# A change to a kernel

A Trainium2 kernel in raw Bass. Each change is traced through the code before it is run; then its result is given, and at the end why.

## The inputs

From the reference program:

~~~python
D_MODEL = 1024
BATCH = 1
SEQ = 1024
DEPTH = 1
DEC_BATCH = 8
DEC_SEQ = 1
PAST_LEN = 2048
PAGE_SIZE = 128
MLA_HEADS = 8
QK_NOPE = 64
QK_ROPE = 32
QK_HEAD = QK_NOPE + QK_ROPE
V_HEAD = 64
Q_LORA = 256
KV_LORA = 256
ROPE_THETA = 10000.0
Q_BLOCK = 128
MLA_SCALE = QK_HEAD ** -0.5
C_CONV = 512
CONV_W = 31
MEM_TOKENS = 256
MEM_HEADS = 4
MEM_HD = 128
MEM_W = MEM_HEADS * MEM_HD
MEM_SCALE = MEM_HD ** -0.5
N_BRANCH = 3
IN_COLS = Q_LORA + KV_LORA + QK_ROPE + 2 * C_CONV + MEM_W + N_BRANCH * D_MODEL
N_EXPERTS = 64
TOP_K = 8
D_EXPERT = 256
D_SHARED = 256
ROUTED_SCALE = 2.5
MOE_BLOCK = 128
EPS = 1e-6
kernel_name = 'mla_conformer_memory_moe_decode_step'
~~~

The reference program's inputs, by name, type and shape:

~~~text
x_prompt: float32 [1, 1024, 1024]
x_sample: float32 [8, 1, 1024]
mem_prompt: float32 [1, 256, 1024]
cache_latent: float32 [1, 160, 128, 256]
cache_krope: float32 [1, 160, 128, 32]
state_conv: float32 [1, 8, 30, 512]
cache_mem_k: float32 [1, 8, 256, 4, 128]
cache_mem_v: float32 [1, 8, 256, 4, 128]
page_table: int32 [8, 16]
g_attn_norm: float32 [1, 1024]
w_in: float32 [1, 1024, 5152]
g_q_lora: float32 [1, 256]
w_uq: float32 [1, 256, 768]
g_q_mla: float32 [1, 96]
g_kv_lora: float32 [1, 256]
w_uk: float32 [1, 256, 8, 64]
w_uv: float32 [1, 256, 8, 64]
g_k_mla: float32 [1, 96]
w_o_mla: float32 [1, 512, 1024]
w_dw: float32 [1, 31, 512]
b_dw: float32 [1, 512]
g_conv_ln: float32 [1, 512]
b_conv_ln: float32 [1, 512]
w_conv_out: float32 [1, 512, 1024]
g_mem_norm: float32 [1, 1024]
w_mem_kv: float32 [1, 1024, 1024]
g_q_mem: float32 [1, 128]
g_k_mem: float32 [1, 128]
w_o_mem: float32 [1, 512, 1024]
w_out: float32 [1, 1024, 1024]
g_ffn_norm: float32 [1, 1024]
w_router: float32 [1, 1024, 64]
b_router: float32 [1, 64]
w_e_gate: float32 [1, 64, 1024, 256]
w_e_up: float32 [1, 64, 1024, 256]
w_e_down: float32 [1, 64, 256, 1024]
w_s_gate: float32 [1, 1024, 256]
w_s_up: float32 [1, 1024, 256]
w_s_down: float32 [1, 256, 1024]
~~~

## The kernel

This version passes the check below. Parts that the changes do not touch are left out, as marked.

~~~python
from contextlib import ExitStack
import numpy as np
import concourse.bass as bass
from concourse import mybir
F32 = mybir.dt.float32
BF16 = mybir.dt.bfloat16
I32 = mybir.dt.int32
ALU = mybir.AluOpType
ACT = mybir.ActivationFunctionType
AX = mybir.AxisListType
P = 128
D = 1024
KD = D // P
SEQ = 1024
NT = SEQ // P
DB = 8
TOK = SEQ + DB
NHEAD, NOPE, ROPE, VH = 8, 64, 32, 64
QH = NOPE + ROPE
LORA = 256
KL = LORA // P
CC = 512
KC = CC // P
CW = 31
HIST = CW - 1
MT = 256
MH, MHD = 4, 128
MW = MH * MHD
PAST = 2048
PAGE = 128
NPAGE = PAST // PAGE
NPHYS = DB * NPAGE + (DB * NPAGE + 3) // 4
NE, TOPK, DE = 64, 8, 256
C_KR = 2 * LORA
C_CONV = C_KR + ROPE
C_QM = C_CONV + 2 * CC
C_GATE = C_QM + MW
EPS = 1e-6
SC_MLA = QH ** -0.5
SC_MEM = MHD ** -0.5
def spread(ap, n, at=1):
    v = ap.unsqueeze(at)
    shape = list(v.shape)
    shape[at] = n
    return v.broadcast_to(shape)
class Core:
    def __init__(self, nc):
        self.nc = nc
        self.stack = ExitStack()
        self.sems = []
    def __enter__(self):
        self.stack.__enter__()
        return self
    def __exit__(self, *a):
        if self.sems and a[0] is None:
            self.nc.clear_and_free_semaphores(self.sems)
            self.nc.all_engine_barrier()
        return self.stack.__exit__(*a)
    def sb(self, name, shape, dt=F32):
        return self.stack.enter_context(self.nc.sbuf_tensor(name, shape, dt))
    def ps(self, name, cols=512, dt=F32):
        return self.stack.enter_context(self.nc.psum_tensor(name, [P, cols], dt))
    def sem(self, name):
        self.sems.append(self.nc.alloc_semaphore(name))
        return self.sems[-1]
    def start_at_one(self, engine, sems, names):
        for name in names.split():
            engine.sem_inc(sems[name], 1)
    def block(self):
        return self.nc.Block()
def stage_constants(nc, a, keep):
    with Core(nc) as c:
        loaded = c.sem("constants_loaded")
        cleared = c.sem("buffers_cleared")
        with c.block() as block:
            @block.sync
            def _(sp):
                sp.dma_start(keep.ident[:, :], a["k_ident"]).then_inc(loaded, 16)
                sp.dma_start(keep.cos[:, :, :], a["k_cos"].rearrange("(t p) c -> p t c", p=P)).then_inc(loaded, 16)
                sp.dma_start(keep.sin[:, :, :], a["k_sin"].rearrange("(t p) c -> p t c", p=P)).then_inc(loaded, 16)
                sp.wait_ge(loaded, 48)
            @block.gpsimd
            def _(pool):
                pool.memset(keep.mhalf[:, :], -0.5).then_inc(cleared, 1)
                pool.wait_ge(cleared, 1)
# ... lines 86 to 91 left out
        hT = c.sb("mem_hT", [P, KD, P])
# ... lines 93 to 98 left out
        kn = c.sb("mem_kn", [P, MH, MHD])
        pT = c.ps("mem_pT", 1024)
        pK = c.ps("mem_pK")
        pV = c.ps("mem_pV")
        x_in, w_in, g_in, next_in = c.sem("mem_x_in"), c.sem("mem_w_in"), c.sem("mem_g_in"), c.sem("mem_next_in")
        squares, mean, rsq = c.sem("mem_squares"), c.sem("mem_mean"), c.sem("mem_rsq")
        h_ready, hT_psum, hT_ready, kv_psum = c.sem("mem_h_ready"), c.sem("mem_hT_psum"), c.sem("mem_hT_ready"), c.sem("mem_kv_psum")
        v_ready, k_scaled, k_ready, kT_psum, kT_ready, stored = (c.sem(n) for n in (
            "mem_v_ready", "mem_k_scaled", "mem_k_ready", "mem_kT_psum", "mem_kT_ready", "mem_stored"))
# ... lines 108 to 129 left out
            def _(act):
                act.wait_ge(x_in, 16)
                for t in range(2):
                    act.activation(junk[:, :], x[:, t, :], ACT.Square, accum_out=ss[:, t:t + 1]).then_inc(squares, 1)
                    act.wait_ge(kv_psum, 2 * t + 2)
                    act.activation(k[:, :], pK[:, :], ACT.Copy).then_inc(squares, 1)
                    act.activation(keep.mv[:, t, :], pV[:, :], ACT.Copy).then_inc(v_ready, 1)
                    act.wait_ge(kT_psum, t + 1)
                    act.activation(keep.mkT[:, :, t * P:(t + 1) * P], pT[:, 0:MW].rearrange("p (h n) -> p h n", h=MH),
                                   ACT.Copy).then_inc(kT_ready, 1)
            @block.gpsimd
            def _(pool):
                for t in range(2):
                    pool.wait_ge(mean, 2 * t + 1)
                    pool.tensor_tensor(rs[:, 0:1], ss[:, 2:3], keep.mhalf[:, 0:1], ALU.pow).then_inc(rsq, 1)
                    pool.wait_ge(mean, 2 * t + 2)
                    pool.tensor_tensor(rs[:, 4:8], ss[:, 4:8], keep.mhalf[:, 0:MH], ALU.pow).then_inc(rsq, 1)
# ... lines 147 to 192 left out
        self.sem, self.base, self.per, self.n = sem, t * per, per, 0
# ... lines 194 to 202 left out
def stage_tokens(nc, a, o, keep):
    SM = 16
    with Core(nc) as c:
        w_lat, w_qm, w_uq, w_uk, w_uv = keep.token_weights
# ... lines 207 to 214 left out
        hT = c.sb("hT_tile", [P, KD, P])
# ... lines 216 to 236 left out
        oT = c.sb("oT_tile", [P, 2, 4 * P])
# ... lines 238 to 246 left out
        pT = c.ps("pT", 1024)
# ... lines 248 to 254 left out
        qn, kn, ckv, kr, qmn = keep.qn, keep.kn, keep.ckv, keep.kr, keep.qmn
# ... lines 256 to 260 left out
        S = {n: c.sem("t_" + n) for n in names}
        LOOPS = range(0, NT - 2, 2)
        VS = 16
        with c.block() as block:
# ... lines 265 to 486 left out
            def _(pe):
                def front(t):
# ... lines 489 to 523 left out
                def attention(t, nk):
# ... lines 525 to 538 left out
                    def scores(i):
                        if i >= 2:
                            pe.wait_ge(S["s_masked"], 1 + NHEAD * t + i - 1)
                        for j in range(0, nk, 4):
                            to = min(j + 4, nk)
# ... lines 544 to 570 left out
                    mm.then_inc(S["moT_psum"], 1)
                for first in LOOPS:
                    with pe.Fori(first, first + 2) as t:
                        front(t)
                        memory(t)
                        attention(t, first + 2)
                for t in (NT - 2, NT - 1):
                    front(t)
# ... lines 579 to 725 stand in the diff
    JH = NPAGE * NHEAD
    MJ = MT // P
    with Core(nc) as c:
        w_uk = c.sb("ws_uk", [P, KL, NHEAD * NOPE])
        w_uv = c.sb("ws_uv", [P, KL, NHEAD * VH])
        w_ukT = c.sb("ws_ukT", [NOPE, NHEAD, KL, P])
        g_k = c.sb("gs_k", [P, QH])
        table = c.sb("pages", [1, DB * NPAGE], I32)
# ... lines 734 to 755 left out
        sq = [c.sb(f"sqs{p}", [P, NHEAD, NOPE]) for p in range(2)]
        ssk = c.sb("ssk", [P, NPAGE, NHEAD])
        sskr = c.sb("sskr", [P, NPAGE])
        half = c.sb("half", [P, JH])
# ... lines 760 to 767 left out
        mkT = c.sb("mkTs", [P, MJ * MH, P])
# ... lines 769 to 776 left out
        pT = c.ps("pTs", 1024)
        pK = [c.ps("pKs0"), c.ps("pKs1")]
        pS, pX, pC, pR = c.ps("pSs"), c.ps("pXs"), c.ps("pCs"), c.ps("pRs")
        S = {n: c.sem("s_" + n) for n in """w_in table_in set_v set_a set_p set_d cleared kr_sq rot_v rot_ready krT_psum krT_ready
# ... lines 781 to 783 left out
        lat_in = [c.sem(f"s_lat_in{p}") for p in range(2)]
        mem_in = [c.sem(f"s_mem_in{p}") for p in range(2)]
        LOADS = 16 * 2 * NPAGE
        with c.block() as block:
            @block.sync
            def _(sp):
                sp.dma_start(table[:, :], a["page_table"].rearrange("(o b) n -> o (b n)", o=1)).then_inc(S["table_in"], 16)
                sp.dma_start(w_uk[:, :, :], a["w_uk"][0].rearrange("(k p) h n -> p k (h n)", p=P)).then_inc(S["w_in"], 16)
                sp.dma_start(w_uv[:, :, :], a["w_uv"][0].rearrange("(k p) h n -> p k (h n)", p=P)).then_inc(S["w_in"], 16)
                sp.dma_start(g_k[:, :], a["g_k_mla"][0].partition_broadcast(P)).then_inc(S["w_in"], 16)
                sp.wait_ge(S["cleared"], 5)
                sp.dma_start(new[0:1, :, 0:LORA], keep.ckv[0:DB, :]).then_inc(S["new_in"], 16)
                sp.wait_ge(S["table_in"], 16)
                with sp.Fori(0, DB // 2) as j:
                    for p in range(2):
                        b = 2 * j + p
                        sp.wait_ge(S["used"], b + 1)
                        for n in range(NPAGE):
                            page = sp.value_load(table[0:1, bass.ds(b * NPAGE + n, 1)], min_val=0, max_val=NPHYS - 1)
                            sp.dma_start(lat[p][:, n, 0:LORA], a["cache_latent"][0][bass.ds(page, 1)].rearrange("o s c -> (o s) c")).then_inc(lat_in[p], 16)
                            sp.dma_start(krp[p][:, n, :], a["cache_krope"][0][bass.ds(page, 1)].rearrange("o s c -> (o s) c")).then_inc(lat_in[p], 16)
                        for dst, name in ((mk, "cache_mem_k"), (mvs, "cache_mem_v")):
                            sp.dma_start(dst[p][:, :, :], a[name][0][bass.ds(b, 1)].rearrange("o (j p) h d -> p (o j) (h d)", p=P)).then_inc(mem_in[p], 16)
            @block.gpsimd
            def _(pool):
                for buf in lat:
                    pool.memset(buf[:, :, LORA:LC], 1.0).then_inc(S["cleared"], 1)
                pool.memset(new[:, :, LORA:LC], 1.0).then_inc(S["cleared"], 1)
                pool.memset(half[:, :], -0.5).then_inc(S["cleared"], 1)
                pool.memset(onesr[:, :], 1.0).then_inc(S["cleared"], 1)
                pool.wait_ge(S["set_v"], 4)
                pool.dma_start(snr[0:1, :, :], sn[:, :]).then_inc(S["set_p"], 16)
                pool.sem_inc(S["used"], 2)
                with pool.Fori(0, DB) as b:
                    for g in range(NG):
                        pool.wait_ge(S["n_ready"], 1 + NG * b + g + 1)
                        if g == 0:
                            pool.wait_ge(S["s_ready"], 1 + 2 * b)
                            pool.sem_inc(S["passed_p"], 1)
                        pool.tensor_tensor(rk[:, 4 * g:4 * g + 4, :], ssk[:, 4 * g:4 * g + 4, :], half[:, 0:4 * NHEAD].rearrange("p (j h) -> p j h", h=NHEAD),
                                           ALU.pow).then_inc(S["r_ready"], 1)
                pool.wait_ge(S["set_p"], 16)
            @block.scalar
            def _(act):
# ... lines 828 to 948 left out
                    v.tensor_tensor(pn[0:1, 0, :], snr[0:1, b, :], mb[0:1, 1, :], ALU.subtract).then_inc(S["centred"], 1)
# ... lines 950 to 968 left out
            def _(pe):
                I = keep.ident
                pe.wait_ge(S["w_in"], 48)
                for half_ in range(2):
                    pe.wait_ge(S["set_a"], half_)
                    for h in range(4):
                        for k in range(KL):
                            at = (h * KL + k) * P
# ... lines 977 to 983 left out
                for i in range(4):
                    for h in range(NHEAD):
                        at = (i * NHEAD + h) * DB
# ... lines 987 to 991 left out
                for k in range(KL):
                    for h in range(NHEAD):
                        at = (k * NHEAD + h) * DB
# ... lines 995 to 1013 left out
                def sequence(j, p, last=False):
# ... lines 1015 to 1017 left out
                    for g in range(NG):
# ... lines 1019 to 1022 left out
                        for i in range(4):
                            n = 4 * g + i
                            if n >= 2:
                                pe.wait_ge(S["sq_ready"], NPAGE * b + n - 1)
# ... lines 1027 to 1052 left out
                    pe.transpose(pX[0:1, 192:192 + MJ * MH], m1[0:MJ * MH, 1:2], I[0:MJ * MH, 0:MJ * MH]).then_inc(S["m1T_psum"], 1)
                    pe.wait_ge(S["m2_ready"], b + 1)
                    pe.matmul(pX[:, 256:272], onesr[0:1, :], m2[0:1, :, :].rearrange("p w h -> p (w h)"), start=True, stop=True).then_inc(S["mb_psum"], 1)
# ... lines 1056 to 1067 left out
                    pe.sem_inc(S["passed"], 1)
# ... lines 1069 to 1074 left out
                        sequence(j, p)
                for p in range(2):
                    sequence(DB // 2 - 1, p, last=p == 1)
                pe.wait_ge(S["ctxT_ready"], 1 + DB)
                for h in range(NHEAD):
                    for k in range(KL):
                        mm = pe.matmul(pK[0][0:DB, h * VH:(h + 1) * VH], ctxT[:, k, h, :], w_uv[:, k, h * VH:(h + 1) * VH], start=k == 0, stop=k == KL - 1)
                mm.then_inc(S["end_psum"], 1)
                pe.wait_ge(S["end_v"], 1)
# ... lines 1084 to 1119 stand in the diff
            def _(act):
                for w in range(2):
# ... lines 1122 to 1172 stand in the diff
GR = 32
NG_E = CAP // GR
GT = -(-(-(-TOK // GR)) // NG_E) * NG_E
ROUND = 12582912.0
def stage_mixer(nc, a, keep):
    NTT = NT + 1
    with Core(nc) as c:
        w_out = c.sb("w_out", [P, KD, D])
        w_r = c.sb("w_router", [P, KD, NE])
# ... lines 1182 to 1185 left out
        before = c.sb("before", [P, P])
        ones = c.sb("ones_f", [P, P])
# ... lines 1188 to 1194 left out
        hT = c.sb("h2T", [P, KD, P])
# ... lines 1196 to 1206 left out
        wt = c.sb("weights", [P, NE])
# ... lines 1208 to 1227 left out
        pX, pT, pD = c.ps("pXf", 1024), c.ps("pTf", 1024), c.ps("pDf", 1024)
        pR, pGU = c.ps("pRf"), c.ps("pGUf")
        w_out_in = [c.sem(f"f_w_out_in{half}") for half in range(2)]
        S = {n: c.sem("f_" + n) for n in """w_in small_in set_p trash_in x_in x_cleared mT_ready x2_psum x2_ready squares
# ... lines 1232 to 1236 left out
        with c.block() as block:
            @block.sync
            def _(sp):
# ... lines 1240 to 1274 left out
            def _(pool):
# ... lines 1276 to 1344 left out
                    v.tensor_scalar(n1[:, :], ss[:, :], 1.0 / D, EPS, ALU.mult, ALU.add).then_inc(S["mean"], 1)
# ... lines 1346 to 1481 left out
def stage_experts(nc, a, o, keep):
    CB = CAP - P
    CQ = D // 4
    W = 4
    Y0 = 3 * W
    with Core(nc) as c:
        wg = [c.sb(f"we_g{p}", [P, KD, DE]) for p in range(W)]
# ... lines 1489 to 1503 left out
        pG = [c.ps(f"pGe{p}") for p in range(2)]
        pU = [c.ps(f"pUe{p}") for p in range(2)]
        pY = [c.ps(f"pYe{i}") for i in range(2)]
        pZ = c.ps("pZe")
        S = {n: c.sem("e_" + n) for n in """table_in rows_ready gi_ready si_ready g_psum u_psum silu_ready h_ready xT_ready y_psum y_act y_vec
            rows_added passed copied""".split()}
# ... lines 1510 to 1530 left out
        with c.block() as block:
# ... lines 1532 to 1586 left out
            def _(act):
# ... lines 1588 to 1610 left out
            def _(v):
                def rows(q):
                    v.wait_ge(S["table_in"], 16 * q + 16)
                    v.wait_ge(S["y_act"], 3 + 3 * NE * q)
                    for i in range(4):
                        at = slice(GR * i, GR * i + GR)
# ... lines 1617 to 1636 left out
                def gate(q, j, r):
                    u = NE * q + W * j + r
                    v.wait_ge(S["silu_ready"], u + 1)
                    v.wait_ge(S["u_psum"], u + 1)
                    v.tensor_tensor(h[r % 2][:, :, :], sg[r % 2][:, :, :], pU[r % 2][:, 0:2 * CAP].rearrange("p (f n) -> p f n", f=2), ALU.mult).then_inc(S["h_ready"], 1)
# ... lines 1642 to 1665 left out
            def _(pe):
                pe.sem_inc(S["y_psum"], Y0)
                def gate_up(q, j, r):
# ... lines 1669 to 1672 left out
                    for dst, w, done in ((pG, wg, "g_psum"), (pU, wu, "u_psum")):
# ... lines 1674 to 1676 left out
                        mm.then_inc(S[done], 1)
                def down(q, j, r):
# ... lines 1679 to 1681 left out
                    for half in range(2):
                        pe.wait_ge(S["y_act"], 3 * u + half + 1)
# ... lines 1684 to 1699 left out
def program(nc, a, o):
    keep = Keep()
    keep.o_dram = nc.dram_tensor("attention_out", [NT, P, 2, 4 * P], F32, kind="Internal").ap()
    keep.h_dram = nc.dram_tensor("tokens_normed", [ROWS, D], F32, kind="Internal").ap()
    keep.acc_dram = nc.dram_tensor("sums", [ROWS, D], F32, kind="Internal").ap()
    keep.table = nc.dram_tensor("slot_records", [GR * NE * GT, 2], F32, kind="Internal").ap()
    with Core(nc) as top:
        keep.ident = top.sb("ident", [P, P])
# ... lines 1708 to 1739 stand in the diff
def constants():
    positions = np.arange((NPAGE + 1) * P)
    positions[PAST:] = PAST
    rates = (10000.0 ** (-np.arange(ROPE // 2, dtype=np.float32) / (ROPE // 2))).astype(np.float32)
    angles = positions.astype(np.float32)[:, None] * rates[None]
    cos, sin = np.cos(angles), np.sin(angles)
    row, column, tile = np.arange(P), np.arange(SEQ), np.arange(NT + 1)
    made = dict(
        ident=np.eye(P),
        cos=np.concatenate([cos, cos], 1),
        sin=np.concatenate([sin, sin], 1),
        mask=np.where(column[None, :] <= column[:, None], 0.0, -1e30),
        before=np.triu(np.ones((P, P)), 1),
# ... lines 1753 to 1782 left out
    for name, (shape, _) in _OUTS.items():
# ... lines 1784 to 1787 left out
~~~

## The check

Each version is built for the chip and then run in the instruction-level simulator with its race detector on. The run must end, and the outputs must be finite and agree with the reference within bounds. A version can fail by a data race, a semaphore race, a deadlock, NaN or inf, wrong values, a read of memory that it has not written, or a refusal by the build. The simulator fills memory that was never written with NaN and refuses most reads of bytes that still belong to an earlier tile. The race detector takes semaphore waits and drains, with what follows from them, as order. Queue order serves between TensorE's matmuls and transposes, except in the row-tile case below; on another engine it does not order a compute instruction's write after an earlier compute instruction's read, whatever the distance. It also counts as data races, when nothing orders them, two engines on one PSUM bank and 32-partition quadrant, reads included; two matmuls from different row tiles of one tiling mode into one bank and quadrant; and two Pool instructions in which different Q7 cores both read or both write the same 16 partitions, the cores being counted from each operand's start partition. A wait on an engine's compute instruction covers its earlier compute instructions. Most reads of SBUF or PSUM bytes last written under another tensor's name are refused, padding included.

## Change 1, to the kernel above

~~~diff
--- before.py
+++ after.py
@@ -579,147 +579,6 @@
                     memory(t)
                     attention(t, NT)
                 front(NT)
-def stage_conv(nc, a, o, keep):
-    GROUPS = ((0, 512), (512, 512), (SEQ, DB))
-    with Core(nc) as c:
-        w = c.sb("w_conv", [P, KD, 2 * CC])
-        taps = c.sb("taps", [P, KC, CW])
-        wrow = c.sb("tap_rows", [CW, CC])
-        b_dw = c.sb("b_dw", [P, KC])
-        g_ln = c.sb("g_ln", [P, KC])
-        b_ln = c.sb("b_ln", [P, KC])
-        sig = c.sb("sig", [P, TOK])
-        hist = c.sb("hist", [P, KC, HIST + SEQ])
-        state = c.sb("state", [120, 2, CC])
-        hist_s = c.sb("hist_s", [P, KC, DB, CW])
-        prod_s = c.sb("prod_s", [P, DB, CW])
-        y = c.sb("y_conv", [P, KC, TOK])
-        mean = c.sb("ln_mean", [P, TOK])
-        ones = c.sb("ones", [P, P])
-        last = c.sb("last_rows", [HIST, CC])
-        last_s = c.sb("last_rows_s", [DB, CC])
-        eps = c.sb("eps", [P, 1])
-        sq = keep.convT
-        pU, pG, pM = c.ps("pU", 1024), c.ps("pG", 1024), c.ps("pM", 1024)
-        pX, pT = c.ps("pX"), c.ps("pTc")
-        w_in = [c.sem(f"c_w_in{i}") for i in range(KC)]
-        S = {n: c.sem("c_" + n) for n in """small_in state_in cleared u_psum sig_ready glu_ready taps_psum taps_ready
-            state_psum state_ready tap conv_s mean_psum mean_ready centred squares var_psum sqrt_ready recip normed
-            conv_ready last_psum last_ready stored state_moved""".split()}
-        with c.block() as block:
-            @block.sync
-            def _(sp):
-                wv = a["w_in"][0].rearrange("(k p) n -> p k n", p=P)
-                sp.dma_start(wrow[:, :], a["w_dw"][0]).then_inc(S["small_in"], 16)
-                for dst, name in ((b_dw, "b_dw"), (g_ln, "g_conv_ln"), (b_ln, "b_conv_ln")):
-                    sp.dma_start(dst[:, :], a[name][0].rearrange("(k p) -> p k", p=P), allow_slow_non_contiguous=True).then_inc(S["small_in"], 16)
-                sp.dma_start(state[:, :, :], a["state_conv"][0].rearrange("(g b) r c -> (b r) g c", g=2)).then_inc(S["state_in"], 16)
-                for i in range(KC):
-                    for part in (i * P, CC + i * P):
-                        sp.dma_start(w[:, :, part:part + P], wv[:, :, C_CONV + part:C_CONV + part + P]).then_inc(w_in[i], 16)
-                sp.dma_start(o["conv_s"][:, 0:HIST - 1, :], a["state_conv"][0][:, 1:HIST, :]).then_inc(S["state_moved"], 16)
-                sp.wait_ge(S["last_ready"], 2)
-                sp.dma_start(o["conv_p"], last[:, :]).then_inc(S["stored"], 16)
-                sp.dma_start(o["conv_s"][:, HIST - 1, :], last_s[:, :]).then_inc(S["stored"], 16)
-                sp.wait_ge(S["stored"], 32)
-                sp.wait_ge(S["state_moved"], 16)
-            @block.gpsimd
-            def _(pool):
-                pool.memset(ones[:, :], 1.0).then_inc(S["cleared"], 1)
-                pool.memset(hist[:, :, 0:HIST], 0.0).then_inc(S["cleared"], 1)
-                pool.memset(eps[:, :], EPS).then_inc(S["cleared"], 1)
-            @block.scalar
-            def _(act):
-                act.wait_ge(S["taps_psum"], 1)
-                act.activation(taps[:, :, :], pT[:, 0:KC * CW].rearrange("p (k n) -> p k n", k=KC), ACT.Copy).then_inc(S["taps_ready"], 1)
-                for g in range(2):
-                    act.wait_ge(S["state_psum"], g + 1)
-                    act.activation(hist_s[:, :, 4 * g:4 * g + 4, 0:HIST],
-                                   pT[:, 0:480].rearrange("p (k b r) -> p k b r", k=KC, b=4), ACT.Copy).then_inc(S["state_ready"], 1)
-                for i in range(KC):
-                    act.wait_ge(S["u_psum"], i + 1)
-                    act.wait_ge(S["glu_ready"], i)
-                    act.activation(sig[:, 0:SEQ], pG[:, :], ACT.Sigmoid)
-                    act.activation(sig[:, SEQ:TOK], pX[:, DB:2 * DB], ACT.Sigmoid).then_inc(S["sig_ready"], 1)
-                act.wait_ge(S["centred"], 1)
-                act.activation(sq[:, :, :], y[:, :, :], ACT.Square).then_inc(S["squares"], 1)
-                act.wait_ge(S["var_psum"], 1)
-                act.activation(mean[:, 0:SEQ], pM[:, :], ACT.Sqrt, scale=1.0 / CC, bias=eps[:, :])
-                act.activation(mean[:, SEQ:TOK], pX[:, 16:16 + DB], ACT.Sqrt, scale=1.0 / CC, bias=eps[:, :]).then_inc(S["sqrt_ready"], 1)
-                for i in range(KC):
-                    act.wait_ge(S["normed"], i + 1)
-                    act.activation(keep.convT[:, i, :], y[:, i, :], ACT.Silu, scale=g_ln[:, i:i + 1], bias=b_ln[:, i:i + 1]).then_inc(S["conv_ready"], 1)
-            @block.vector
-            def _(v):
-                v.wait_ge(S["small_in"], 64)
-                v.wait_ge(S["taps_ready"], 1)
-                v.wait_ge(S["state_ready"], 2)
-                v.wait_ge(S["cleared"], 3)
-                for i in range(KC):
-                    v.wait_ge(S["sig_ready"], i + 1)
-                    v.tensor_tensor(hist[:, i, HIST:], pU[:, :], sig[:, 0:SEQ], ALU.mult)
-                    v.tensor_tensor(hist_s[:, i, :, HIST], pX[:, 0:DB], sig[:, SEQ:TOK], ALU.mult).then_inc(S["glu_ready"], 1)
-                    v.wait_ge(S["glu_ready"], i + 1)
-                    v.tensor_scalar(y[:, i, 0:SEQ], hist[:, i, 0:SEQ], taps[:, i, 0:1], b_dw[:, i:i + 1], ALU.mult, ALU.add).then_inc(S["tap"], 1)
-                    for j in range(1, CW):
-                        v.wait_ge(S["tap"], CW * i + j)
-                        v.scalar_tensor_tensor(y[:, i, 0:SEQ], hist[:, i, j:j + SEQ], taps[:, i, j:j + 1], y[:, i, 0:SEQ],
-                                               ALU.mult, ALU.add).then_inc(S["tap"], 1)
-                    v.tensor_tensor(prod_s[:, :, :], hist_s[:, i, :, :], spread(taps[:, i, :], DB), ALU.mult).then_inc(S["conv_s"], 1)
-                    v.wait_ge(S["conv_s"], 3 * i + 1)
-                    v.tensor_reduce(y[:, i, SEQ:TOK], prod_s[:, :, :], AX.X, ALU.add).then_inc(S["conv_s"], 1)
-                    v.wait_ge(S["conv_s"], 3 * i + 2)
-                    v.tensor_scalar(y[:, i, SEQ:TOK], y[:, i, SEQ:TOK], b_dw[:, i:i + 1], None, ALU.add).then_inc(S["conv_s"], 1)
-                v.wait_ge(S["mean_psum"], 1)
-                v.tensor_scalar(mean[:, 0:SEQ], pM[:, :], -1.0 / CC, None, ALU.mult)
-                v.tensor_scalar(mean[:, SEQ:TOK], pX[:, 0:DB], -1.0 / CC, None, ALU.mult).then_inc(S["mean_ready"], 1)
-                v.wait_ge(S["mean_ready"], 1)
-                v.tensor_tensor(y[:, :, :], y[:, :, :], spread(mean[:, :], KC), ALU.add).then_inc(S["centred"], 1)
-                v.wait_ge(S["sqrt_ready"], 1)
-                v.reciprocal(mean[:, :], mean[:, :]).then_inc(S["recip"], 1)
-                v.wait_ge(S["recip"], 1)
-                for i in range(KC):
-                    v.tensor_tensor(y[:, i, :], y[:, i, :], mean[:, :], ALU.mult).then_inc(S["normed"], 1)
-                v.wait_ge(S["last_psum"], 1)
-                v.tensor_copy(last[:, :], pG[0:HIST, 0:CC]).then_inc(S["last_ready"], 1)
-                v.tensor_copy(last_s[:, :], pG[0:DB, CC:2 * CC]).then_inc(S["last_ready"], 1)
-            @block.tensor
-            def _(pe):
-                pe.wait_ge(S["small_in"], 64)
-                for i in range(KC):
-                    mm = pe.transpose(pT[:, i * CW:(i + 1) * CW], wrow[:, i * P:(i + 1) * P], keep.ident[0:CW, 0:CW])
-                mm.then_inc(S["taps_psum"], 1)
-                pe.wait_ge(S["state_in"], 16)
-                pe.wait_ge(S["taps_ready"], 1)
-                for g in range(2):
-                    pe.wait_ge(S["state_ready"], g)
-                    for i in range(KC):
-                        mm = pe.transpose(pT[:, i * 120:(i + 1) * 120], state[:, g, i * P:(i + 1) * P], keep.ident[0:120, 0:120])
-                    mm.then_inc(S["state_psum"], 1)
-                for i in range(KC):
-                    pe.wait_ge(w_in[i], 32)
-                    pe.wait_ge(S["glu_ready"], i)
-                    for dst, base, xcol in ((pU, 0, 0), (pG, CC, DB)):
-                        for at, n in GROUPS:
-                            out = dst[:, at:at + n] if n == 512 else pX[:, xcol:xcol + n]
-                            for k in range(KD):
-                                mm = pe.matmul(out, w[:, k, base + i * P:base + (i + 1) * P], keep.hT[:, k, at:at + n], start=k == 0, stop=k == KD - 1)
-                    mm.then_inc(S["u_psum"], 1)
-                pe.wait_ge(S["conv_s"], 3 * KC)
-                pe.wait_ge(S["cleared"], 3)
-                for src, done, wait in ((y, "mean_psum", None), (sq, "var_psum", "squares")):
-                    if wait:
-                        pe.wait_ge(S[wait], 1)
-                    for at, n in GROUPS:
-                        out = pM[:, at:at + n] if n == 512 else pX[:, (16 if wait else 0):(16 if wait else 0) + n]
-                        for i in range(KC):
-                            mm = pe.matmul(out, ones[:, :], src[:, i, at:at + n], start=i == 0, stop=i == KC - 1)
-                    mm.then_inc(S[done], 1)
-                for i in range(KC):
-                    pe.transpose(pG[0:HIST, i * P:(i + 1) * P], hist[:, i, SEQ:SEQ + HIST], keep.ident[:, :])
-                for i in range(KC):
-                    mm = pe.transpose(pG[0:DB, CC + i * P:CC + (i + 1) * P], hist_s[:, i, :, HIST], keep.ident[:, :])
-                mm.then_inc(S["last_psum"], 1)
 def stage_sample(nc, a, o, keep):
     LC = LORA + 1
     NG = NPAGE // 4
@@ -1084,36 +943,80 @@
                 for k in range(4):
                     mm = pe.transpose(pX[:, k * DB:(k + 1) * DB], o_s[:, k * P:(k + 1) * P], I8)
                 mm.then_inc(S["end_psum"], 1)
-def stage_merge(nc, a, keep):
-    GROUPS = tuple((i * (TOK // 3), TOK // 3) for i in range(3))
-    NU = 3 * len(GROUPS)
+def stage_merge(nc, a, o, keep):
+    GN = TOK // 3
+    GROUPS = tuple((i * GN, GN) for i in range(3))
+    W = 4
+    NB_GLU, NB_AC, NB_B = KC, 2 * KD, KD
+    U_AC, U_B, U_END = 3 * NB_GLU, 3 * (NB_GLU + NB_AC), 3 * (NB_GLU + NB_AC + NB_B)
+    U_LAST, U_MEAN, U_VAR = U_AC + 12, U_AC + 24, U_AC + 36
+    PROMPT_END = SEQ - 2 * GN
+    NTAP = KC * CW
     with Core(nc) as c:
-        wg = [c.sb(f"w_gate{p}", [P, 3, KD, P]) for p in range(2)]
-        wo = [c.sb(f"w_o{p}", [P, 3, 4, P]) for p in range(2)]
+        ring = [c.sb(f"branch_w{r}", [P, 2 * KD, P]) for r in range(W)]
         oT = c.sb("oT", [P, 2, 4, TOK])
-        sig = c.sb("gate_sig", [P, 3, 512])
-        tmp = c.sb("gated", [P, 512])
+        sig = c.sb("gate_sig", [P, 3, GN])
+        tmp = c.sb("gated", [P, GN])
+        taps = c.sb("taps", [P, KC, CW])
+        wrow = c.sb("tap_rows", [CW, CC])
+        b_dw = c.sb("b_dw", [P, KC])
+        g_ln = c.sb("g_ln", [P, KC])
+        b_ln = c.sb("b_ln", [P, KC])
+        hist = c.sb("hist", [P, KC, HIST + SEQ])
+        hist_s = c.sb("hist_s", [P, KC, DB, CW])
+        prod_s = c.sb("prod_s", [P, DB, CW])
+        y = c.sb("y_conv", [P, KC, TOK])
+        convT = c.sb("convT", [P, KC, TOK])
+        mean = c.sb("ln_mean", [P, TOK])
+        state = convT[0:120, 0:2, 0:CC]
+        ones = c.sb("ones", [P, P])
+        last = c.sb("last_rows", [HIST, CC])
+        last_s = c.sb("last_rows_s", [DB, CC])
+        eps = c.sb("eps", [P, 1])
         pG = [c.ps(f"pGate{i}") for i in range(3)]
-        pY = [c.ps(f"pBranch{i}") for i in range(3)]
-        S = {n: c.sem("m_" + n) for n in "o_in o_sample unit_psum sig_ready unit_used gated".split()}
-        w_in = [c.sem(f"m_w_in{p}") for p in range(2)]
-        w_used = c.sem("m_w_used")
+        pY = [c.ps(f"pBranch{i}") for i in range(2)]
+        pM = c.ps("pM", 1024)
+        pX = c.ps("pXs")
+        pMs = pX[:, 0:2 * DB]
+        S = {n: c.sem("m_" + n) for n in """small_in state_in cleared o_in o_sample unit_psum sig_ready unit_used gated taps_psum taps_ready
+            state_psum state_ready tap conv_s mean_psum mean_ready centred squares var_psum sqrt_ready recip normed conv_ready
+            last_psum last_ready stored state_moved""".split()}
+        w_in = [c.sem(f"m_w_in{r}") for r in range(W)]
+        def columns(name, at, n):
+            return a[name][0].rearrange("(k p) n -> p k n", p=P)[:, :, at:at + n]
         with c.block() as block:
             @block.sync
             def _(sp):
-                def weights(j, p):
-                    cc = 2 * j + p
-                    sp.wait_ge(w_used, cc + 1)
-                    for g in range(3):
-                        sp.dma_start(wg[p][:, g, :, :], a["w_in"][0][:, C_GATE + g * D:C_GATE + (g + 1) * D].rearrange("(k p) n -> p k n", p=P)[:, :, bass.ds(cc * P, P)]).then_inc(w_in[p], 16)
-                    for g, name in enumerate(("w_o_mla", "w_conv_out", "w_o_mem")):
-                        sp.dma_start(wo[p][:, g, :, :], a[name][0].rearrange("(k p) n -> p k n", p=P)[:, :, bass.ds(cc * P, P)]).then_inc(w_in[p], 16)
-                with sp.Fori(0, KD // 2) as j:
-                    for p in range(2):
-                        weights(j, p)
+                def weights(b, parts):
+                    if b >= W:
+                        sp.wait_ge(S["unit_psum"], 3 * (b - W) + 3)
+                    at = 0
+                    for name, col, rows in parts:
+                        sp.dma_start(ring[b % W][:, at:at + rows, :], columns(name, col, P)).then_inc(w_in[b % W], 16)
+                        at += rows
+                for i in range(NB_GLU):
+                    weights(i, (("w_in", C_CONV + i * P, KD), ("w_in", C_CONV + CC + i * P, KD)))
+                    if i == 0:
+                        sp.dma_start(wrow[:, :], a["w_dw"][0]).then_inc(S["small_in"], 16)
+                        for dst, name in ((b_dw, "b_dw"), (g_ln, "g_conv_ln"), (b_ln, "b_conv_ln")):
+                            sp.dma_start(dst[:, :], a[name][0].rearrange("(k p) -> p k", p=P), allow_slow_non_contiguous=True).then_inc(S["small_in"], 16)
+                        sp.dma_start(state, a["state_conv"][0].rearrange("(g b) r c -> (b r) g c", g=2)).then_inc(S["state_in"], 16)
+                sp.dma_start(o["conv_s"][:, 0:HIST - 1, :], a["state_conv"][0][:, 1:HIST, :]).then_inc(S["state_moved"], 16)
+                for cc in range(KD):
+                    weights(NB_GLU + 2 * cc, (("w_in", C_GATE + cc * P, KD), ("w_o_mla", cc * P, 4)))
+                    weights(NB_GLU + 2 * cc + 1, (("w_in", C_GATE + 2 * D + cc * P, KD), ("w_o_mem", cc * P, 4)))
+                sp.wait_ge(S["last_ready"], 2)
+                sp.dma_start(o["conv_p"], last[:, :]).then_inc(S["stored"], 16)
+                sp.dma_start(o["conv_s"][:, HIST - 1, :], last_s[:, :]).then_inc(S["stored"], 16)
+                for cc in range(KD):
+                    weights(NB_GLU + NB_AC + cc, (("w_in", C_GATE + D + cc * P, KD), ("w_conv_out", cc * P, 4)))
+                sp.wait_ge(S["stored"], 32)
+                sp.wait_ge(S["state_moved"], 16)
             @block.gpsimd
             def _(pool):
-                pool.sem_inc(w_used, 2)
+                pool.memset(ones[:, :], 1.0).then_inc(S["cleared"], 1)
+                pool.memset(hist[:, :, 0:HIST], 0.0).then_inc(S["cleared"], 1)
+                pool.memset(eps[:, :], EPS).then_inc(S["cleared"], 1)
                 pool.tensor_copy(oT[:, 0, :, SEQ:TOK], keep.oT_s[:, :, :]).then_inc(S["o_sample"], 1)
                 pool.tensor_copy(oT[:, 1, :, SEQ:TOK], keep.moT_s[:, :, :]).then_inc(S["o_sample"], 1)
             @block.scalar
@@ -1122,51 +1025,166 @@
                     for k in range(4):
                         act.dma_start(oT[:, w, k, 0:SEQ].rearrange("p (t n) -> p t n", t=NT),
                                       keep.o_dram[:, :, w, k * P:(k + 1) * P].rearrange("t p n -> p t n")).then_inc(S["o_in"], 16)
-                c.start_at_one(act, S, "gated")
-                with act.Fori(0, KD // 2) as j:
-                    for p in range(2):
-                        for u in range(NU):
-                            n = GROUPS[u // 3][1]
-                            act.wait_ge(S["unit_psum"], NU * (2 * j + p) + u + 1)
-                            act.activation(sig[:, u % 3, 0:n], pG[u % 3][:, 0:n], ACT.Sigmoid).then_inc(S["sig_ready"], 1)
+                act.sem_inc(S["gated"], 1)
+                act.wait_ge(S["taps_psum"], 1)
+                act.activation(taps[:, :, :], pM[:, 0:KC * CW].rearrange("p (k n) -> p k n", k=KC), ACT.Copy).then_inc(S["taps_ready"], 1)
+                for g in range(2):
+                    act.wait_ge(S["state_psum"], g + 1)
+                    act.activation(hist_s[:, :, 4 * g:4 * g + 4, 0:HIST],
+                                   pM[:, 512:992].rearrange("p (k b r) -> p k b r", k=KC, b=4), ACT.Copy).then_inc(S["state_ready"], 1)
+                for u in range(U_END):
+                    act.wait_ge(S["unit_psum"], u + 1)
+                    act.activation(sig[:, u % 3, :], pG[u % 3][:, 0:GN], ACT.Sigmoid).then_inc(S["sig_ready"], 1)
+                    if u == U_MEAN + 2:
+                        act.wait_ge(S["centred"], 1)
+                        act.activation(convT[:, :, :], y[:, :, :], ACT.Square).then_inc(S["squares"], 1)
+                    if u == U_VAR:
+                        act.wait_ge(S["var_psum"], 1)
+                        act.activation(mean[:, 0:SEQ], pM[:, :], ACT.Sqrt, scale=1.0 / CC, bias=eps[:, :])
+                        act.activation(mean[:, SEQ:TOK], pMs[:, DB:2 * DB], ACT.Sqrt, scale=1.0 / CC, bias=eps[:, :]).then_inc(S["sqrt_ready"], 1)
+                    if U_VAR + 2 <= u < U_VAR + 2 + KC:
+                        i = u - U_VAR - 2
+                        act.wait_ge(S["normed"], i + 1)
+                        act.activation(convT[:, i, :], y[:, i, :], ACT.Silu, scale=g_ln[:, i:i + 1], bias=b_ln[:, i:i + 1]).then_inc(S["conv_ready"], 1)
             @block.vector
             def _(v):
                 v.sem_inc(S["unit_used"], 3)
-                with v.Fori(0, KD // 2) as j:
-                    for p in range(2):
-                        cc = 2 * j + p
-                        for u in range(NU):
-                            at, n = GROUPS[u // 3]
-                            merged = keep.mergedT[:, cc, at:at + n]
-                            done = 2 * 3 * cc + 2 * (u // 3)
-                            v.wait_ge(S["sig_ready"], NU * cc + u + 1)
-                            if u % 3 == 0:
-                                v.tensor_tensor(merged, sig[:, 0, 0:n], pY[0][:, 0:n], ALU.mult).then_inc(S["unit_used"], 1)
-                                continue
-                            v.wait_ge(S["gated"], 1 + done + u % 3 - 1)
-                            v.tensor_tensor(tmp[:, 0:n], sig[:, u % 3, 0:n], pY[u % 3][:, 0:n], ALU.mult).then_inc(S["unit_used"], 1)
-                            v.wait_ge(S["unit_used"], 3 + NU * cc + u + 1)
-                            v.tensor_tensor(merged, merged, tmp[:, 0:n], ALU.add).then_inc(S["gated"], 1)
+                v.wait_ge(S["small_in"], 64)
+                v.wait_ge(S["taps_ready"], 1)
+                v.wait_ge(S["state_ready"], 2)
+                v.wait_ge(S["cleared"], 3)
+                def conv(first, to):
+                    for n in range(first, min(to, NTAP)):
+                        i, j = divmod(n, CW)
+                        if j == 0:
+                            v.wait_ge(S["unit_used"], 3 + 3 * i + 3)
+                            v.tensor_scalar(y[:, i, 0:SEQ], hist[:, i, 0:SEQ], taps[:, i, 0:1], b_dw[:, i:i + 1], ALU.mult, ALU.add).then_inc(S["tap"], 1)
+                            continue
+                        v.wait_ge(S["tap"], n)
+                        v.scalar_tensor_tensor(y[:, i, 0:SEQ], hist[:, i, j:j + SEQ], taps[:, i, j:j + 1], y[:, i, 0:SEQ],
+                                               ALU.mult, ALU.add).then_inc(S["tap"], 1)
+                        if j == CW - 1:
+                            v.tensor_tensor(prod_s[:, :, :], hist_s[:, i, :, :], spread(taps[:, i, :], DB), ALU.mult).then_inc(S["conv_s"], 1)
+                            v.wait_ge(S["conv_s"], 3 * i + 1)
+                            v.tensor_reduce(y[:, i, SEQ:TOK], prod_s[:, :, :], AX.X, ALU.add).then_inc(S["conv_s"], 1)
+                            v.wait_ge(S["conv_s"], 3 * i + 2)
+                            v.tensor_scalar(y[:, i, SEQ:TOK], y[:, i, SEQ:TOK], b_dw[:, i:i + 1], None, ALU.add).then_inc(S["conv_s"], 1)
+                done = 0
+                for u in range(U_AC):
+                    i, g = divmod(u, 3)
+                    v.wait_ge(S["sig_ready"], u + 1)
+                    if g < 2:
+                        v.tensor_tensor(hist[:, i, HIST + g * GN:HIST + (g + 1) * GN], pY[u % 2][:, 0:GN], sig[:, g, :], ALU.mult).then_inc(S["unit_used"], 1)
+                    else:
+                        v.tensor_tensor(hist[:, i, HIST + 2 * GN:], pY[u % 2][:, 0:PROMPT_END], sig[:, g, 0:PROMPT_END], ALU.mult)
+                        v.tensor_tensor(hist_s[:, i, :, HIST], pY[u % 2][:, PROMPT_END:GN], sig[:, g, PROMPT_END:GN], ALU.mult).then_inc(S["unit_used"], 1)
+                    if u >= 2:
+                        conv(done, done + 6)
+                        done += 6
+                def merge(u, cc, first):
+                    g = u % 3
+                    at, n = GROUPS[g]
+                    merged = keep.mergedT[:, cc, at:at + n]
+                    v.wait_ge(S["sig_ready"], u + 1)
+                    if first:
+                        v.tensor_tensor(merged, sig[:, g, :], pY[u % 2][:, 0:n], ALU.mult).then_inc(S["unit_used"], 1)
+                        return 0
+                    v.wait_ge(S["unit_used"], 3 + u - 2)
+                    v.wait_ge(S["gated"], 1 + merges)
+                    v.tensor_tensor(tmp[:, :], sig[:, g, :], pY[u % 2][:, 0:n], ALU.mult).then_inc(S["unit_used"], 1)
+                    v.wait_ge(S["unit_used"], 3 + u + 1)
+                    v.tensor_tensor(merged, merged, tmp[:, :], ALU.add).then_inc(S["gated"], 1)
+                    return 1
+                merges = 0
+                for u in range(U_AC, U_B):
+                    b = u // 3 - NB_GLU
+                    merges += merge(u, b // 2, b % 2 == 0)
+                    conv(done, done + 4)
+                    done += 4
+                    if u == U_LAST + 1:
+                        v.wait_ge(S["last_psum"], 1)
+                        v.tensor_copy(last[:, :], pM[0:HIST, 0:CC]).then_inc(S["last_ready"], 1)
+                        v.tensor_copy(last_s[:, :], pM[0:DB, CC:2 * CC]).then_inc(S["last_ready"], 1)
+                    if u == U_MEAN + 1:
+                        v.wait_ge(S["mean_psum"], 1)
+                        v.tensor_scalar(mean[:, 0:SEQ], pM[:, :], -1.0 / CC, None, ALU.mult)
+                        v.tensor_scalar(mean[:, SEQ:TOK], pMs[:, 0:DB], -1.0 / CC, None, ALU.mult).then_inc(S["mean_ready"], 1)
+                        v.wait_ge(S["mean_ready"], 1)
+                        v.tensor_tensor(y[:, :, :], y[:, :, :], spread(mean[:, :], KC), ALU.add).then_inc(S["centred"], 1)
+                    if u == U_VAR:
+                        v.wait_ge(S["sqrt_ready"], 1)
+                        v.reciprocal(mean[:, :], mean[:, :]).then_inc(S["recip"], 1)
+                        v.wait_ge(S["recip"], 1)
+                    if U_VAR + 1 <= u < U_VAR + 1 + KC:
+                        i = u - U_VAR - 1
+                        v.tensor_tensor(y[:, i, :], y[:, i, :], mean[:, :], ALU.mult).then_inc(S["normed"], 1)
+                assert done >= NTAP
+                for u in range(U_B, U_END):
+                    merges += merge(u, u // 3 - NB_GLU - NB_AC, False)
             @block.tensor
             def _(pe):
-                branch = (lambda at, n, k: oT[:, 0, k, at:at + n], lambda at, n, k: keep.convT[:, k, at:at + n], lambda at, n, k: oT[:, 1, k, at:at + n])
-                with pe.Fori(0, KD // 2) as j:
-                    for p in range(2):
-                        pe.wait_ge(w_in[p], 96 * j + 96)
-                        for u in range(NU):
-                            at, n = GROUPS[u // 3]
-                            g = u % 3
-                            pe.wait_ge(S["unit_used"], NU * (2 * j + p) + u + 1)
+                pe.wait_ge(S["small_in"], 64)
+                for i in range(KC):
+                    mm = pe.transpose(pM[:, i * CW:(i + 1) * CW], wrow[:, i * P:(i + 1) * P], keep.ident[0:CW, 0:CW])
+                mm.then_inc(S["taps_psum"], 1)
+                pe.wait_ge(S["state_in"], 16)
+                for g in range(2):
+                    pe.wait_ge(S["state_ready"], g)
+                    for i in range(KC):
+                        mm = pe.transpose(pM[:, 512 + i * 120:512 + (i + 1) * 120], state[:, g, i * P:(i + 1) * P], keep.ident[0:120, 0:120])
+                    mm.then_inc(S["state_psum"], 1)
+                for i in range(NB_GLU):
+                    pe.wait_ge(w_in[i], 32)
+                    for g, (at, n) in enumerate(GROUPS):
+                        u = 3 * i + g
+                        for out, half, free in ((pG[g], KD, u + 1), (pY[u % 2], 0, u + 2)):
+                            pe.wait_ge(S["unit_used"], free)
                             for k in range(KD):
-                                pe.matmul(pG[g][:, 0:n], wg[p][:, g, k, :], keep.hT[:, k, at:at + n], start=k == 0, stop=k == KD - 1)
-                            if u == 0:
-                                pe.wait_ge(S["o_in"], 128)
-                                pe.wait_ge(S["o_sample"], 2)
-                            for k in range(4):
-                                mm = pe.matmul(pY[g][:, 0:n], wo[p][:, g, k, :], branch[g](at, n, k), start=k == 0, stop=k == 3)
-                            mm.then_inc(S["unit_psum"], 1)
-                        pe.wait_ge(S["unit_psum"], NU * (2 * j + p) + NU)
-                        pe.sem_inc(w_used, 1)
+                                mm = pe.matmul(out[:, 0:n], ring[i][:, half + k, :], keep.hT[:, k, at:at + n], start=k == 0, stop=k == KD - 1)
+                        mm.then_inc(S["unit_psum"], 1)
+                def block_of(first, r, branch):
+                    for g, (at, n) in enumerate(GROUPS):
+                        u = first + g
+                        pe.wait_ge(S["unit_used"], u + 1)
+                        for k in range(KD):
+                            pe.matmul(pG[g][:, 0:n], ring[r][:, k, :], keep.hT[:, k, at:at + n], start=k == 0, stop=k == KD - 1)
+                        pe.wait_ge(S["unit_used"], u + 2)
+                        for k in range(4):
+                            mm = pe.matmul(pY[u % 2][:, 0:n], ring[r][:, KD + k, :], branch[:, k, at:at + n], start=k == 0, stop=k == 3)
+                        mm.then_inc(S["unit_psum"], 1)
+                def sums(src, col):
+                    for at in (0, 512):
+                        for i in range(KC):
+                            pe.matmul(pM[:, at:at + 512], ones[:, :], src[:, i, at:at + 512], start=i == 0, stop=i == KC - 1)
+                    for i in range(KC):
+                        mm = pe.matmul(pMs[:, col:col + DB], ones[:, :], src[:, i, SEQ:TOK], start=i == 0, stop=i == KC - 1)
+                    return mm
+                pe.wait_ge(S["o_in"], 128)
+                pe.wait_ge(S["o_sample"], 2)
+                for j in range(NB_AC // W):
+                    for r in range(W):
+                        pe.wait_ge(w_in[r], 32 * j + 64)
+                        block_of(U_AC + 3 * (W * j + r), r, oT[:, r % 2, :, :])
+                    if j == 0:
+                        for i in range(KC):
+                            pe.transpose(pM[0:HIST, i * P:(i + 1) * P], hist[:, i, SEQ:SEQ + HIST], keep.ident[:, :])
+                        for i in range(KC):
+                            mm = pe.transpose(pM[0:DB, CC + i * P:CC + (i + 1) * P], hist_s[:, i, :, HIST], keep.ident[:, :])
+                        mm.then_inc(S["last_psum"], 1)
+                    if j == 1:
+                        pe.wait_ge(S["last_ready"], 2)
+                        pe.wait_ge(S["conv_s"], 3 * KC)
+                        pe.wait_ge(S["cleared"], 3)
+                        sums(y, 0).then_inc(S["mean_psum"], 1)
+                    if j == 2:
+                        pe.wait_ge(S["mean_ready"], 1)
+                        pe.wait_ge(S["squares"], 1)
+                        sums(convT, DB).then_inc(S["var_psum"], 1)
+                pe.wait_ge(S["conv_ready"], KC)
+                for j in range(NB_B // W):
+                    for r in range(W):
+                        pe.wait_ge(w_in[r], 32 * (NB_AC // W + j) + 64)
+                        block_of(U_B + 3 * (W * j + r), r, convT)
 CAP = 192
 TRASH = CAP
 ROWS = TOK + TRASH
@@ -1708,32 +1726,31 @@
         keep.mhalf = top.sb("minus_half", [P, 16])
         keep.mergedT = top.sb("mergedT", [P, KD, TOK])
         with Core(nc) as mid:
-            keep.cos = mid.sb("cos", [P, NPAGE + 1, ROPE])
-            keep.sin = mid.sb("sin", [P, NPAGE + 1, ROPE])
             keep.hT = mid.sb("hT", [P, KD, TOK])
-            keep.mv = mid.sb("mv", [P, MT // P, MW])
-            keep.mkT = mid.sb("mkT", [P, MH, MT])
-            keep.qn = mid.sb("qn", [P, NHEAD * QH])
-            keep.kn = mid.sb("kn", [P, NHEAD * QH])
-            keep.ckv = mid.sb("ckv", [P, LORA])
-            keep.kr = mid.sb("kr", [P, ROPE])
-            keep.qmn = mid.sb("qmn", [P, MW])
-            stage_constants(nc, a, keep)
-            with Core(nc) as front:
-                keep.token_weights = (
-                    front.sb("w_lat", [P, KD, C_CONV]),
-                    front.sb("w_qm", [P, KD, MW]),
-                    front.sb("w_uq", [P, KL, NHEAD * QH]),
-                    front.sb("w_uk", [P, KL, NHEAD * NOPE]),
-                    front.sb("w_uv", [P, KL, NHEAD * VH]))
-                stage_memory(nc, a, o, keep)
-                stage_tokens(nc, a, o, keep)
-            keep.convT = mid.sb("convT", [P, KC, TOK])
-            stage_conv(nc, a, o, keep)
             keep.oT_s = mid.sb("oT_s", [P, 4, DB])
             keep.moT_s = mid.sb("moT_s", [P, MH, DB])
-            stage_sample(nc, a, o, keep)
-            stage_merge(nc, a, keep)
+            with Core(nc) as att:
+                keep.cos = att.sb("cos", [P, NPAGE + 1, ROPE])
+                keep.sin = att.sb("sin", [P, NPAGE + 1, ROPE])
+                keep.mv = att.sb("mv", [P, MT // P, MW])
+                keep.mkT = att.sb("mkT", [P, MH, MT])
+                keep.qn = att.sb("qn", [P, NHEAD * QH])
+                keep.kn = att.sb("kn", [P, NHEAD * QH])
+                keep.ckv = att.sb("ckv", [P, LORA])
+                keep.kr = att.sb("kr", [P, ROPE])
+                keep.qmn = att.sb("qmn", [P, MW])
+                stage_constants(nc, a, keep)
+                with Core(nc) as front:
+                    keep.token_weights = (
+                        front.sb("w_lat", [P, KD, C_CONV]),
+                        front.sb("w_qm", [P, KD, MW]),
+                        front.sb("w_uq", [P, KL, NHEAD * QH]),
+                        front.sb("w_uk", [P, KL, NHEAD * NOPE]),
+                        front.sb("w_uv", [P, KL, NHEAD * VH]))
+                    stage_memory(nc, a, o, keep)
+                    stage_tokens(nc, a, o, keep)
+                stage_sample(nc, a, o, keep)
+            stage_merge(nc, a, o, keep)
         keep.passes = top.sb("passes", [1, 1], I32)
         stage_mixer(nc, a, keep)
         stage_experts(nc, a, o, keep)
~~~

### Trace

1. The hunks in order.
 - Hunk 1 deletes `stage_conv`: its SBUF and PSUM buffers, its `c_` semaphores and its use of `keep.convT`.
 - Hunk 2 turns `stage_merge` into a fused stage. It adds a four-slot weight `ring`, the conv buffers, `state` as a view of `convT`, and PSUM `pG` x3, `pY` x2, `pM` (1024) and `pX` named `"pXs"`. It adds 32 semaphores and an unrolled SP weight queue.
 - Hunk 3 gives act, vector and tensor bodies for units 0..83: GLU 0..11, branches A/C 12..59, branch B 60..83.
 - Hunk 4 moves cos, sin, mv, mkT, qn and others into a scope `att` that closes before merge, moves `oT_s` and `moT_s` earlier, and passes `o` to merge.

2. Shapes. TOK = 1032, GN = 344, PROMPT_END = 1024 - 688 = 336. For g = 2, `hist[:, i, HIST + 2 * GN:]` has 1054 - 718 = 336 columns, and `PROMPT_END:GN` has 8 = DB. U_AC = 12, U_B = 60, U_END = 84, U_LAST = 24, U_MEAN = 36, U_VAR = 48. A 344-column fp32 output fits one bank. PSUM uses 3 + 2 + 2 + 1 = 8 banks, exactly all of them.

3. SBUF in merge, bytes per partition. ident 512, mhalf 64, mergedT 33024, hT 33024 and the two small tensors 256 give 66880. Ring 32768, oT 33024, sig 4128 and tmp 1376 bring 138176. taps 496, wrow 2048, small vectors 48, hist 16864, hist_s 3968 and prod_s 992 bring 162592. y and convT 33024, mean 4128, ones 512, last rows 4096 and eps 4 bring 204356. The usable size in the Trainium skill's "SBUF — State Buffer" is about 208 KiB, so about 8.5 KB remain. Tokens grows by 256 bytes; its total cannot be formed. Sample shrinks by convT.

4. Do ring loads overwrite weights in use? Load b waits `3 * (b - W) + 3`: b = 4 waits 3 (units 0..2 done), b = 12 waits 27, b = 27 waits 72. PE waits `w_in[i]` 32 for GLU, `32 * j + 64` for A/C (64, then 160 at j = 3), and 192 for B at j = 0. Slot r has had 1, 2, ..., 6 loads of 32 by then. Since each later load follows the unit_psum of the block that waited, no increment of a later load can meet an earlier wait. Closed.

5. Contents. GLU puts value columns in rows 0..7 and gate columns in 8..15; PE uses `KD` for `pG` and `0` for `pY`, and sigmoid is on `pG`, as the old pU/pG split had it. A/C alternates w_o_mla and w_o_mem, while `oT[:, r % 2]` picks 0 and 1 likewise. Merge uses `b // 2` as cc. In B, cc = u//3 - 20. Each agrees with SP's columns.

6. PSUM rotation. `unit_used` starts at 3 and is 3 + u + 1 after unit u. `pG[g]` waits u + 1, so unit u-3 is done; `pY[u % 2]` waits u + 2, so unit u-2 is done. Unit 0 needs 1 and 2, both below 3. Unit 83 needs 85, so unit 81 is done. Vector's unit follows `sig_ready`, so act's read of pG is covered too. Act overwriting `sig[:, u % 3]` follows unit_psum u + 1, which follows unit u-3 on vector. No two engines meet in one bank here.

7. Setup transposes. Taps go to pM bank 0 (columns 0..123), state to bank 1 (512..991). The old wait on `taps_ready` is gone; can act read the bank PE writes? Act reads bank 0 while PE writes bank 1, and g = 1 waits `state_ready` 1. The banks separate them. The next pM write follows unit 23, which waits unit_used 25, after vector's `state_ready` 2 wait.

8. State view. `state` is `convT[0:120, 0:2, 0:CC]`, loaded under the name convT. Its next writer is the Square at u = 38, after state_psum 2 on the same engine. Square writes all of convT, so no stale part is read.

9. Conv schedule. At u = 2, n = 0..5 and the j = 0 wait is 6; unit_used is 6. n = 31 falls at u = 7 with wait 9 against 11. n = 62 falls at u = 12 with wait 12 against 16, and n = 93 at u = 20 needs 15. Ten GLU calls give 60 taps and sixteen A/C calls reach 124 at u = 27. `v.wait_ge(S["tap"], n)` asks for exactly the n earlier taps. prod_s for i+1 follows the `conv_s` 3i+2 wait, so the reduce has finished reading it.

10. Merge hazards on vector. The first write of merged is unit u-3, and `3 + u - 2` = u + 1 shows it complete. tmp reuse waits `gated` 1 + merges, which is all gated increments so far, act's one included; no other increments can meet it. The add waits 3 + u + 1. `merges += merge(...)` reads the old count inside, as needed.

11. Last rows. After unit 23 PE transposes hist and hist_s into pM without blocking; hist units ended at 11. Vector copies at u = 25, then `last_ready` 2 guards the mean sums after unit 35. SP waits `last_ready` only after load 19 (unit_psum 48), so B loads are not circular.

12. Mean and variance. PE waits conv_s 12, reached at vector u = 27, so no cycle. Vector at u = 37 reads pM and pMs, centres y; act at u = 38 squares. PE after unit 47 waits mean_ready and squares, then writes pM and pMs columns 8..15; the mean columns were already read. Act at 48 reads them and overwrites mean, whose centring read ended before `centred`. eps reaches act through PE's `cleared` wait and var_psum. Vector at u = 48 waits sqrt_ready, which needs only act's unit 48. No circle appears.

13. Final conv. Vector scales y for i = 0..3 at u = 49..52, and act writes convT at u = 50..53 after `normed` i + 1. The squares in convT were read before var_psum. g_ln and b_ln are covered by vector's small_in wait through normed. PE waits `conv_ready` 4 before unit 60, and act gets there by unit 53.

14. Scopes. `att` owns no semaphores, so its exit adds no barrier; `stage_sample` exits with one first, and merge allocates after it. oT_s and moT_s stay in `mid` until merge's pool copies. The input tensor oT is covered by `o_in` 128 and `o_sample` 2.

15. Names. `"pXs"` was already used by sample's pX, freed by then. Does the builder refuse a repeated name? The other printed buffer names look distinct, and the Trainium skill does not say. The bytes in pMs are written by matmul before each read, so data is safe; the build question remains open.

16. Weighing. No race, cycle or wrong index was found. The riskiest new access is the second `sums` into pM and pMs, closed by `pe.wait_ge(S["mean_ready"], 1)`. What remains is the repeated name and the unseen tokens space. The forecast is a pass.

Verdict before the run: it passes the check (chance of passing: 77 in 100).

### Result

The version was refused by the build.

~~~text
ValueError: Tensor name 'pXs' already used (TensorDebugInfo(tensor_name='pXs', format='NC', shape=VecI64([128, 512])))
  line 1802, in kernel: program(nc, a, o)
  line 1753, in program: stage_merge(nc, a, o, keep)
  line 979, in stage_merge: pX = c.ps("pXs")
  line 62, in ps: return self.stack.enter_context(self.nc.psum_tensor(name, [P, cols], dt))
~~~

## Trying a fix

Step 15 left this fault open. The message names `pX = c.ps("pXs")` in `stage_merge`, while `stage_sample` had already given `pXs` to a [128, 512] PSUM tensor. Freeing it does not free its name, so `stage_merge` needs an unused one.

~~~diff
--- before.py
+++ after.py
@@ -977,5 +977,5 @@
         pY = [c.ps(f"pBranch{i}") for i in range(2)]
         pM = c.ps("pM", 1024)
-        pX = c.ps("pXs")
+        pX = c.ps("pX")
         pMs = pX[:, 0:2 * DB]
         S = {n: c.sem("m_" + n) for n in """small_in state_in cleared o_in o_sample unit_psum sig_ready unit_used gated taps_psum taps_ready
~~~

The name `pX` was used by `stage_conv` beside the other stages in the passing version, and the change deletes that stage, so no second holder should remain. Shape, bank and every access stay the same, and PSUM still totals 8 banks. The earlier buffers of `stage_merge` got past the name test. The remaining risk is a race or a wrong value that the refusal hid, since the fused stage has never run; the recounted waits show none. Chance of passing: 88 in 100.

The patched version passed the check.

The run confirms that `"pX"` is free and that the fused stage, with its waits and PSUM sharing, passes the whole check; the patched version was not run on a chip. The patch cures the fault for the check. It changes one string, adds no order and gives up no part of the change. No other printed buffer name needs mending.

## Why change 1 failed

The rule that decides the case is that one program, calling `sbuf_tensor` and `psum_tensor` with explicit names as `sb` and `ps` do here, may use a tensor name once, even after the tensor's scope has closed. It comes from the builder's message; `program` calls `stage_sample(nc, a, o, keep)` before `stage_merge(nc, a, o, keep)`.

Before the change the old `stage_merge` had no such tensor and `stage_conv` called its own one `"pX"`, so each of the two names had one user.

On a chip. The build refuses this version, so no program exists and nothing reaches a chip.

The trace in hindsight. Step 15 found the place and asked the right question. It then left the question open, and step 16 forecast a pass. Its words "freed by then" speak for the bytes of the tensor and say nothing about its name.

The printed code hints at the answer. Stages that never coexist still spell their buffers apart: `"mem_hT"`, `"hT_tile"` and `"h2T"`, or `"mem_pT"`, `"pT"` and `"pTs"`. Names that the diff reuses from `stage_conv`, such as `"taps"` and `"y_conv"`, are free because the same diff deletes that stage. `"pXs"` was the one duplicate visible.

Steps 1, 2 and 3 hold on a recount. `S` has 28 names and `w_in` has four, which gives the 32 semaphores; PSUM takes 8 banks; and the SBUF sum stays under about 208 KiB. Step 10 says that the first write of `merged` is unit u-3. That holds for the A/C units 12..59 only; in branch B the earlier writes of `merged` lie further back, and the same waits cover them. The pass of the patched version also bears out the forecast of step 16 that no race or cycle stood in the fused stage, as far as the check can see.

When a change adds a tensor to one stage of a raw Bass program with an explicit name, through `sbuf_tensor` or `psum_tensor` called as here, search its name string through every other stage that is still built, closed scopes included, because such a call refuses a name used earlier in the same program.
